# Larger per-expert slot capacity, with row gathers and scatters issued at a size chosen from the expert's token count

A Trainium2 kernel in raw Bass, reviewed for correctness before it was run.

## The reference

~~~python
import jax, jax.numpy as jnp
from jax import lax
import numpy as np
D_MODEL = 1024
BATCH = 1
SEQ = 512
DEPTH = 2
N_MIXERS = 2
N_POOL_LAYERS = (DEPTH + 1) // 2
N_SGU_LAYERS = DEPTH // 2
POOL_WINDOWS = (2, 4, 8, 16)
POOL_GROUPS = 4
POOL_WIDTH = D_MODEL
POOL_GROUP_DIM = POOL_WIDTH // POOL_GROUPS
SGU_CHUNK = 128
SGU_HEADS = 4
SGU_WIDTH = 2 * D_MODEL
SGU_HEAD_DIM = SGU_WIDTH // SGU_HEADS
N_EXPERTS = 64
TOP_K = 8
N_GROUPS = 8
TOPK_GROUPS = 4
EXPERT_DIM = D_MODEL // 4
SHARED_DIM = EXPERT_DIM
ROUTED_SCALE = 2.5
EXPERT_BLOCK = 128
DEEPNORM_ALPHA = (2 * DEPTH) ** 0.25
DEEPNORM_BETA = (8 * DEPTH) ** -0.25
LN_EPS = 1e-5
kernel_name = "hybrid_pool_sgu_moe_deepnorm"
def layer_norm(x, g, b):
    xf = x.astype(jnp.float32)
    mu = jnp.mean(xf, axis=-1, keepdims=True)
    xc = xf - mu
    var = jnp.mean(jnp.square(xc), axis=-1, keepdims=True)
    y = xc * lax.rsqrt(var + LN_EPS) * g.astype(jnp.float32) + b.astype(jnp.float32)
    return y.astype(x.dtype)
def pool_mixer(x, w_in, w_grp, scale, w_out):
    bsz, s, _ = x.shape
    z = (x @ w_in).astype(jnp.float32).reshape(bsz, s, POOL_GROUPS, POOL_GROUP_DIM)
    cs = jnp.cumsum(z, axis=1)
    t = jnp.arange(1, s + 1, dtype=jnp.float32)
    pooled = []
    for g, w in enumerate(POOL_WINDOWS):
        c = cs[:, :, g]
        prev = jnp.pad(c[:, : s - w], ((0, 0), (w, 0), (0, 0)))
        mean = (c - prev) / jnp.minimum(t, float(w))[None, :, None]
        pooled.append(mean - z[:, :, g])
    pooled = jnp.stack(pooled, axis=2)
    y = jnp.einsum('bsgc,gcd->bsgd', pooled, w_grp.astype(jnp.float32))
    y = y.reshape(bsz, s, POOL_WIDTH) * scale.astype(jnp.float32)
    return y.astype(x.dtype) @ w_out
def sgu_mixer(x, w_in, b_in, ln_g, ln_b, w_s, b_s, w_out):
    bsz, s, _ = x.shape
    h = jax.nn.gelu(x @ w_in + b_in)
    u, v = h[..., :SGU_WIDTH], h[..., SGU_WIDTH:]
    v = layer_norm(v, ln_g, ln_b)
    v = v.reshape(bsz, s // SGU_CHUNK, SGU_CHUNK, SGU_HEADS, SGU_HEAD_DIM)
    causal = jnp.tril(jnp.ones((SGU_CHUNK, SGU_CHUNK), dtype=w_s.dtype))
    ws = w_s * causal[None]
    sv = jnp.einsum('hij,bnjhc->bnihc', ws, v) + b_s.T[:, :, None]
    gated = u * sv.reshape(bsz, s, SGU_WIDTH)
    return gated @ w_out
def moe(x, w_router, router_bias, w_gate, w_up, w_down, sh_gate, sh_up, sh_down):
    bsz, s, d = x.shape
    n_tok = bsz * s
    xf = x.reshape(n_tok, d)
    scores = jax.nn.sigmoid((xf @ w_router).astype(jnp.float32))
    biased = scores + router_bias.astype(jnp.float32)
    grouped = biased.reshape(n_tok, N_GROUPS, N_EXPERTS // N_GROUPS)
    group_score = lax.top_k(grouped, 2)[0].sum(-1)
    _, top_groups = lax.top_k(group_score, TOPK_GROUPS)
    group_mask = jax.nn.one_hot(top_groups, N_GROUPS, dtype=jnp.float32).sum(1) > 0
    expert_mask = jnp.repeat(group_mask, N_EXPERTS // N_GROUPS, axis=1)
    masked = jnp.where(expert_mask, biased, -jnp.inf)
    _, idx = lax.top_k(masked, TOP_K)
    gate = jnp.take_along_axis(scores, idx, axis=1)
    gate = gate / jnp.sum(gate, axis=-1, keepdims=True) * ROUTED_SCALE
    n_assign = n_tok * TOP_K
    flat_e = idx.reshape(n_assign)
    flat_tok = jnp.repeat(jnp.arange(n_tok, dtype=jnp.int32), TOP_K)
    order = jnp.argsort(flat_e)
    sorted_e = flat_e[order]
    counts = jnp.bincount(flat_e, length=N_EXPERTS)
    starts = jnp.cumsum(counts) - counts
    padded = (counts + EXPERT_BLOCK - 1) // EXPERT_BLOCK * EXPERT_BLOCK
    padded_end = jnp.cumsum(padded)
    padded_start = padded_end - padded
    dest_sorted = (padded_start[sorted_e] + jnp.arange(n_assign, dtype=jnp.int32) - starts[sorted_e]).astype(jnp.int32)
    n_rows = n_assign + N_EXPERTS * EXPERT_BLOCK
    n_blocks = n_rows // EXPERT_BLOCK
    row_tok = jnp.zeros((n_rows,), jnp.int32).at[dest_sorted].set(flat_tok[order])
    block_start = jnp.arange(n_blocks, dtype=jnp.int32) * EXPERT_BLOCK
    block_e = jnp.minimum(jnp.searchsorted(padded_end, block_start, side='right'), N_EXPERTS - 1)
    def expert_block(args):
        tok, e = args
        xb = xf[tok]
        hb = jax.nn.silu(xb @ w_gate[e]) * (xb @ w_up[e])
        return hb @ w_down[e]
    rows = lax.map(expert_block, (row_tok.reshape(n_blocks, EXPERT_BLOCK), block_e))
    rows = rows.reshape(n_rows, d)
    dest = jnp.zeros((n_assign,), jnp.int32).at[order].set(dest_sorted)
    picked = rows[dest].reshape(n_tok, TOP_K, d).astype(jnp.float32)
    routed = jnp.einsum('tkd,tk->td', picked, gate)
    shared = (jax.nn.silu(xf @ sh_gate) * (xf @ sh_up)) @ sh_down
    return (routed.astype(x.dtype) + shared).reshape(bsz, s, d)
def setup_inputs(seed: int = 0) -> dict:
    key = jax.random.key(seed)
    keys = iter(jax.random.split(key, 32))
    def nrm(shape, scale):
        return jax.random.normal(next(keys), shape, jnp.float32) * scale
    beta = DEEPNORM_BETA
    return {
        "x": nrm((BATCH, SEQ, D_MODEL), 1.0),
        "pool_w_in": nrm((N_POOL_LAYERS, D_MODEL, POOL_WIDTH), D_MODEL ** -0.5),
        "pool_w_grp": nrm((N_POOL_LAYERS, POOL_GROUPS, POOL_GROUP_DIM, POOL_GROUP_DIM), POOL_GROUP_DIM ** -0.5),
        "pool_scale": 1.0 + nrm((N_POOL_LAYERS, POOL_WIDTH), 0.1),
        "pool_w_out": nrm((N_POOL_LAYERS, POOL_WIDTH, D_MODEL), beta * POOL_WIDTH ** -0.5),
        "sgu_w_in": nrm((N_SGU_LAYERS, D_MODEL, 2 * SGU_WIDTH), D_MODEL ** -0.5),
        "sgu_b_in": nrm((N_SGU_LAYERS, 2 * SGU_WIDTH), 0.02),
        "sgu_ln_g": 1.0 + nrm((N_SGU_LAYERS, SGU_WIDTH), 0.1),
        "sgu_ln_b": nrm((N_SGU_LAYERS, SGU_WIDTH), 0.02),
        "sgu_w_s": nrm((N_SGU_LAYERS, SGU_HEADS, SGU_CHUNK, SGU_CHUNK), SGU_CHUNK ** -0.5),
        "sgu_b_s": 1.0 + nrm((N_SGU_LAYERS, SGU_HEADS, SGU_CHUNK), 0.1),
        "sgu_w_out": nrm((N_SGU_LAYERS, SGU_WIDTH, D_MODEL), beta * SGU_WIDTH ** -0.5),
        "ln_mix_g": 1.0 + nrm((DEPTH, D_MODEL), 0.1),
        "ln_mix_b": nrm((DEPTH, D_MODEL), 0.02),
        "moe_w_router": nrm((DEPTH, D_MODEL, N_EXPERTS), D_MODEL ** -0.5),
        "moe_router_bias": nrm((DEPTH, N_EXPERTS), 0.01),
        "moe_w_gate": nrm((DEPTH, N_EXPERTS, D_MODEL, EXPERT_DIM), D_MODEL ** -0.5),
        "moe_w_up": nrm((DEPTH, N_EXPERTS, D_MODEL, EXPERT_DIM), D_MODEL ** -0.5),
        "moe_w_down": nrm((DEPTH, N_EXPERTS, EXPERT_DIM, D_MODEL), beta * EXPERT_DIM ** -0.5),
        "moe_sh_gate": nrm((DEPTH, D_MODEL, SHARED_DIM), D_MODEL ** -0.5),
        "moe_sh_up": nrm((DEPTH, D_MODEL, SHARED_DIM), D_MODEL ** -0.5),
        "moe_sh_down": nrm((DEPTH, SHARED_DIM, D_MODEL), beta * SHARED_DIM ** -0.5),
        "ln_ffn_g": 1.0 + nrm((DEPTH, D_MODEL), 0.1),
        "ln_ffn_b": nrm((DEPTH, D_MODEL), 0.02),
    }
def reference(x, pool_w_in, pool_w_grp, pool_scale, pool_w_out, sgu_w_in, sgu_b_in, sgu_ln_g, sgu_ln_b, sgu_w_s, sgu_b_s, sgu_w_out, ln_mix_g, ln_mix_b, moe_w_router, moe_router_bias, moe_w_gate, moe_w_up, moe_w_down, moe_sh_gate, moe_sh_up, moe_sh_down, ln_ffn_g, ln_ffn_b):
    for i in range(DEPTH):
        j = i // N_MIXERS
        if i % N_MIXERS == 0:
            mix = pool_mixer(x, pool_w_in[j], pool_w_grp[j], pool_scale[j], pool_w_out[j])
        else:
            mix = sgu_mixer(x, sgu_w_in[j], sgu_b_in[j], sgu_ln_g[j], sgu_ln_b[j], sgu_w_s[j], sgu_b_s[j], sgu_w_out[j])
        x = layer_norm(DEEPNORM_ALPHA * x + mix, ln_mix_g[i], ln_mix_b[i])
        ffn = moe(x, moe_w_router[i], moe_router_bias[i], moe_w_gate[i], moe_w_up[i], moe_w_down[i], moe_sh_gate[i], moe_sh_up[i], moe_sh_down[i])
        x = layer_norm(DEEPNORM_ALPHA * x + ffn, ln_ffn_g[i], ln_ffn_b[i])
    return x
_drawn_inputs = setup_inputs
def setup_inputs(seed=0):
    import zlib
    import numpy as np
    out = dict(_drawn_inputs(seed))
    spreads = {}
    factors = {'sgu_b_in': 3.479, 'sgu_ln_b': 4.292}
    for name, (base, spread) in spreads.items():
        noise = np.random.default_rng([zlib.crc32(name.encode()), seed]).standard_normal(out[name].shape)
        drawn = base * np.exp(spread * noise) if base else spread * noise
        out[name] = __import__('jax').numpy.asarray(drawn.astype(out[name].dtype))
    for name, factor in factors.items():
        out[name] = (out[name] * factor).astype(out[name].dtype)
    return out
~~~

## The kernel before

This version passed the check below.

Parts that the change does not touch are left out, as marked.

~~~python
from contextlib import ExitStack
import concourse.bass as bass
from concourse import mybir
ALU = mybir.AluOpType
ACT = mybir.ActivationFunctionType
AX = mybir.AxisListType
F32 = mybir.dt.float32
F32R = mybir.dt.float32r
U32 = mybir.dt.uint32
I32 = mybir.dt.int32
P = 128
BANK = 512
CAP = 80
RING = 12
AHEAD = 5
ROWS = 4
WAYS = 4
LATE = 8192
LN_EPS = 1e-5
ROUTED_SCALE = 2.5
WINDOWS = (2, 4, 8, 16)
def count(i, r, div=1, mul=1):
    return i * (mul // div) + mul * (r // div)
def wait(eng, sem, value):
    if isinstance(value, int) and value <= 0:
        return
    eng.wait_ge(sem, value)
def hybrid_trunk(nc, x, pool_w_in, pool_w_grp, pool_scale, pool_w_out, sgu_w_in, sgu_b_in, sgu_ln_g, sgu_ln_b,
                 sgu_w_s, sgu_b_s, sgu_w_out, ln_mix_g, ln_mix_b, moe_w_router, moe_router_bias, moe_w_gate,
                 moe_w_up, moe_w_down, moe_sh_gate, moe_sh_up, moe_sh_down, ln_ffn_g, ln_ffn_b, out):
    _, S, D = x.shape
    DEPTH, E, _, F = moe_w_gate.shape
    T = S // P
    K = D // P
    J = F // P
    TOP = 8
    NG = 8
    EG = E // NG
    TOPG = 4
    SW = sgu_w_in.shape[2] // 2
    KS = SW // P
    HEADS = sgu_w_s.shape[1]
    ALPHA = (2 * DEPTH) ** 0.25
    HALF = D // 2
    PASSES = -(-S // CAP)
    assert D == 1024 and S == 512 and F == 256 and E == 64 and SW == 2048 and RING == 3 * WAYS
    UNIT = 2 * D
    LAG = 4
    LAST_BODY = (E - AHEAD) // WAYS
    RAW = (3, 4, 5, 0, 1, 2)
    RAW_UNITS = (4 + 1 + 4, 8 + 8 + 8)
    GROUP_UNIT = 4
    OUT_UNITS = (4, 8)
    SPLITS = (8, 24)
    raw_at, moe_base, loaded = {}, [], [0] * RING
    for l in range(DEPTH):
        for m in range(RAW_UNITS[l]):
            loaded[RAW[m % len(RAW)]] += 1
            raw_at[l, m] = RAW[m % len(RAW)], 16 * loaded[RAW[m % len(RAW)]]
        moe_base.append(list(loaded))
        for u in range(3 * (E + 1)):
# ... lines 62 to 64 left out
    x1_dram = [nc.dram_tensor(f"mixed_rows_{l}", [S, D], F32, kind="Internal").ap() for l in range(DEPTH)]
    picked_dram = [nc.dram_tensor(f"picked_rows_{l}", [S * TOP, D], F32, kind="Internal").ap() for l in range(DEPTH)]
    with ExitStack() as ctx:
        def sb(name, shape, dt=F32):
            return ctx.enter_context(nc.sbuf_tensor(name, shape, dt))
        def sem(name):
            return ctx.enter_context(nc.semaphore(name))
        ps = [ctx.enter_context(nc.psum_tensor(f"ps{i}", [P, BANK], F32)) for i in range(8)]
        def alias(name, at, shape):
            return nc.alloc_sbuf_tensor_at(name, shape, F32R, offset=at)
        def next_place():
            return -(-nc.sbuf_base // 32) * 32
        ring_at = next_place()
        ring = sb("ring", [P, RING, UNIT])
# ... lines 79 to 90 left out
        sgu_cols = sb("sgu_cols", [P, 3, KS])
        token_idx = [sb(f"token_idx{i}", [P, 1], U32) for i in range(WAYS)]
        row_idx = [sb(f"row_idx{i}", [P, 1], U32) for i in range(WAYS)]
        eps = sb("eps", [P, 1])
        stats = sb("stats", [P, T, 4, 6])
        mv = sb("mv", [P, T, 2])
        std = sb("std", [P, T])
        rstd = sb("rstd", [P, T])
        counts_i = sb("counts_i", [P, E], I32)
        most_i = sb("most_i", [P, 1], I32)
        WORK = 18432
        work_at = next_place()
        work = sb("work", [P, WORK])
        def area(at, *dims):
# ... lines 105 to 108 left out
            v = work[:, at:at + n]
            if len(dims) == 2:
                v = v.rearrange("p (a b) -> p a b", a=dims[0])
            if len(dims) == 3:
                v = v.rearrange("p (a b c) -> p a b c", a=dims[0], b=dims[1])
            return v, at + n
        gain_shift, end = area(0, 2, D)
        ZP = 16 + S
# ... lines 117 to 120 left out
        yT_at, at = at, at + 2 * K * S
        edge, at = area(at, len(WINDOWS), 16)
        v_tok, at = area(0, T, SW)
        gT, at = area(at, KS, S)
# ... lines 125 to 128 left out
        ws_raw, _ = area(T * SW, HEADS, P)
        xg, at = area(end, WAYS, D)
        xgT, at = area(at, 2, K, CAP)
        sil, at = area(at, 2, J * CAP)
        hT, at = area(at, 2, J, CAP)
        y_at = at
        y_sb, at = area(at, WAYS, D)
        onehot, at = area(at, 2, T, CAP)
        slot_no, at = area(at, CAP)
# ... lines 138 to 142 left out
        assert 2 * WAYS >= 2 * ROWS
        rows = [v[:, 2 * n:2 * n + 2, :].rearrange("p k d -> p (k d)") for v in (xg, y_sb) for n in range(WAYS // 2)]
        end_rows = y_at + WAYS * D
        scores, r_at = area(y_at, T, E)
# ... lines 147 to 190 left out
        names = ("mix_ps mix_res "
                 "x1_stored table_ok shg_ps sh_sil_ok sh_h_ok shy_ps base_ok "
                 "o_w o_onehot o_idx_ps o_idx o_gath o_gathered o_t o_xgt_a o_xgt_b o_h o_silu o_hok o_y o_ya o_yb o_scat o_scattered o_done").split()
        L = [{n: sem(f"{n}_{l}") for n in names} for l in range(DEPTH)]
        onehot_ok, idx_ps, idx_ok, t_ps, xgt_a, xgt_b, h_ps, silu_ok, h_ok, y_ps, ya, yb = map(
            sem, ("onehot_ok", "idx_ps", "idx_ok", "t_ps", "xgt_a", "xgt_b", "h_ps", "silu_ok", "h_ok", "y_ps", "ya", "yb"))
        gathered = [sem(f"gathered{i}") for i in range(WAYS)]
        scattered = [sem(f"scattered{i}") for i in range(WAYS)]
        rows_in = [sem(f"rows_in{i}") for i in range(ROWS)]
        logit_ps, score_ok, chosen_ok, pos_ps, slots_ok, zeroed = map(
# ... lines 201 to 203 left out
        def expert_unit(l, i, r, k):
            u = 3 * (r + 1) + k
            place = u % RING
            return place, i * 4 + 16 * (moe_base[l][place] + u // RING + 1)
        def wait_split_used(eng, n):
            l, m = split_units[n]
# ... lines 210 to 220 left out
        def nth(l, i, r):
            return count(i, r) + l * E
        def uses(l, i, r):
            return count(i, r, WAYS, 16) + 16 + l * 16 * (E // WAYS)
        def wait_scattered(eng, l):
            for b in range(WAYS):
                eng.wait_ge(scattered[b], 16 * (E // WAYS) * (l + 1))
        def gate_up_view(place):
            return ring[:, place, :].rearrange("p (c f) -> p c f", c=K)
        def down_view(place):
            return ring[:, place, :].rearrange("p (j d) -> p j d", j=J)
        block = ctx.enter_context(nc.Block())
        @block.sync
        def _(sp):
# ... lines 235 to 251 left out
            def last_raw(l, place):
                return max(m for m in range(RAW_UNITS[l]) if raw_at[l, m][0] == place)
            def load(l, i, r, k, w):
                place, _ = expert_unit(l, 0, r, k)
                src = w[l, bass.ds(count(i, r), 1)].rearrange("o (p c) f -> p (o c f)", p=P)
                sp.dma_start(ring[:, place, :], src).then_inc(landed[place], 16)
            def load_gate_up(l, i, r):
# ... lines 259 to 264 left out
            def load_rows(l):
                wait_scattered(sp, l)
                sp.wait_ge(L[l]["o_done"], 1)
                picks = picked_dram[l].rearrange("(t p k) d -> t p (k d)", t=T, k=TOP)
                for n in range(T * TOP // 2):
                    g = l * T * TOP // 2 + n
# ... lines 271 to 274 left out
            EARLY = 3
            for l in range(DEPTH):
                s = L[l]
                for m, (kind, src) in enumerate(mixer_sources(l)):
                    if l > 0 and m == EARLY:
                        load_rows(l - 1)
                    place = raw_at[l, m][0]
                    if m >= len(RAW):
                        wait_raw_used(l, m - len(RAW))
                    elif l > 0:
                        sp.wait_ge(y_ps if place % 3 == 2 else h_ps, l * E - (WAYS - 1 if place >= 3 else 0))
# ... lines 286 to 312 left out
                for r in range(E - WAYS, E):
                    load_down(l, 0, r)
                    if r + 1 < E:
                        load_gate_up(l, 0, r + 1)
                sp.wait_ge(s["table_ok"], 2)
                n_most = sp.value_load(most_i[0:1, 0:1], min_val=0, max_val=S)
                with sp.If(n_most > CAP):
                    sp.wait_ge(y_ps, E * (l + 1))
                    with sp.Fori(0, E) as e:
                        n_e = sp.value_load(counts_i[0:1, bass.ds(e, 1)], min_val=0, max_val=S)
                        with sp.If(n_e > CAP):
                            for k, w in enumerate((moe_w_gate, moe_w_up, moe_w_down)):
                                src = w[l, bass.ds(e, 1)].rearrange("o (p c) f -> p (o c f)", p=P)
                                sp.dma_start(ring[:, k, :], src).then_inc(s["o_w"], 16)
                            sp.wait_ge(s["o_y"], e * (PASSES - 1) + (PASSES - 1))
                            sp.sem_inc(carrier, 1)
                        with sp.Else():
                            sp.sem_inc(s["o_w"], 48)
                            sp.nop()
                        sp.nop()
                with sp.Else():
                    sp.nop()
            load_rows(DEPTH - 1)
            for t in range(T):
                sp.wait_ge(norm_done, (2 * DEPTH - 1) * T + t + 1)
                sp.dma_start(out[0, t * P:(t + 1) * P, :], x_tok[:, t, :]).then_inc(out_stored, 16)
            sp.wait_ge(out_stored, 16 * T)
        @block.gpsimd
        def _(pool):
            gp = nc.gpsimd
            gp.memset(ident[:, :], 0.0).then_inc(const_step, 1)
            gp.memset(before[:, :], 1.0).then_inc(const_step, 1)
            gp.memset(lower[:, :, :], 1.0).then_inc(const_step, 1)
            gp.memset(ones[:, :], 1.0).then_inc(consts, 1)
            gp.memset(eps[:, :], LN_EPS).then_inc(consts, 1)
            gp.memset(z_pad[:, :, 0:16], 0.0).then_inc(consts, 1)
            gp.memset(win_a[:, 0:16], 0.0).then_inc(consts, 1)
            gp.memset(win_b[:, 0:16], 0.0).then_inc(consts, 1)
            pool.wait_ge(const_step, 3)
            gp.affine_select(out=ident[:, :], in_=ident[:, :], compare_op=ALU.not_equal, fill=1.0, base=0,
                             pattern=[[-1, P]], channel_multiplier=1).then_inc(consts, 1)
            gp.affine_select(out=before[:, :], in_=before[:, :], compare_op=ALU.is_gt, fill=0.0, base=0,
                             pattern=[[1, P]], channel_multiplier=-1).then_inc(consts, 1)
            gp.affine_select(out=lower[:, :, :], in_=lower[:, :, :], compare_op=ALU.is_gt, fill=0.0, base=0,
                             pattern=[[1, NG], [-1, NG]], channel_multiplier=0).then_inc(consts, 1)
            gp.iota(tok_id[:, :], pattern=[[P, T]], base=-LATE, channel_multiplier=1,
                    allow_small_or_imprecise_dtypes=True).then_inc(consts, 1)
            gp.iota(tok_row[:, :], pattern=[[P * TOP, T]], base=-LATE, channel_multiplier=TOP,
                    allow_small_or_imprecise_dtypes=True).then_inc(consts, 1)
            gp.iota(edge, pattern=[[0, len(WINDOWS)], [1, 16]], base=1, channel_multiplier=0,
                    allow_small_or_imprecise_dtypes=True).then_inc(consts, 1)
            passed = pool.alloc_register("passed")
            last_token = pool.to_reg(S - 1)
            last_row = pool.to_reg(S * TOP - 1)
            def load_gain_shift(g, b):
                pool.dma_start(gain_shift[:, 0, :], g.partition_broadcast(P)).then_inc(gain_in, 16)
                pool.dma_start(gain_shift[:, 1, :], b.partition_broadcast(P)).then_inc(gain_in, 16)
            def gather(l, i, r):
                g, b = nth(l, i, r), r % WAYS
                pool.wait_ge(idx_ok, g + 1)
                wait(pool, t_ps, g - WAYS + 1)
                pool.sem_inc(carrier, 1)
                pool.indirect_dma_start(
                    out=xg[0:CAP, b, :], out_offset=None, in_=x1_dram[l][:, :],
                    in_offset=bass.IndirectOffsetOnAxis(ap=token_idx[b][0:CAP, :], axis=0),
                    bounds_check=last_token, oob_is_err=False).then_inc(gathered[b], 16)
            def scatter(l, i, r):
                g, b = nth(l, i, r), r % WAYS
                pool.wait_ge(ya, g + 1)
                pool.wait_ge(yb, g + 1)
                pool.sem_inc(carrier, 1)
                pool.indirect_dma_start(
                    out=picked_dram[l][:, :],
                    out_offset=bass.IndirectOffsetOnAxis(ap=row_idx[b][0:CAP, :], axis=0),
                    in_=y_sb[0:CAP, b, :], in_offset=None,
                    bounds_check=last_row, oob_is_err=False).then_inc(scattered[b], 16)
            for l in range(DEPTH):
                s = L[l]
                if l == 0:
                    load_gain_shift(ln_mix_g[0], ln_mix_b[0])
                else:
                    pool.wait_ge(norm_done, (2 * l - 1) * T + T)
                    pool.dma_start(ws_raw, sgu_w_s[0].rearrange("h i j -> i h j")).then_inc(ws_in, 16)
                    pool.dma_start(bs_row.rearrange("p h i -> p (h i)"),
                                   sgu_b_s[0].rearrange("h i -> (h i)").partition_broadcast(P)).then_inc(ws_in, 16)
                    for u in range(8):
                        if u >= 2:
                            pool.wait_ge(v_add, T * (u - 1))
                        pool.dma_start(v_bias[:, u % 2, :], sgu_b_in[0, SW + u * 256:SW + (u + 1) * 256]
                                       .partition_broadcast(P)).then_inc(bias_in[u % 2], 16)
                        if u == 1:
                            pool.wait_ge(ws_in, 32)
                            gp.affine_select(out=ws_raw, in_=ws_raw, compare_op=ALU.is_ge, fill=0.0, base=0,
                                             pattern=[[0, HEADS], [-1, P]], channel_multiplier=1).then_inc(ws_cut, 1)
                    pool.wait_ge(s["mix_ps"], 2)
                    load_gain_shift(ln_mix_g[l], ln_mix_b[l])
                for t in range(T):
                    pool.wait_ge(norm_done, 2 * l * T + t + 1)
                    pool.dma_start(x1_dram[l][t * P:(t + 1) * P, :], x_tok[:, t, :]).then_inc(s["x1_stored"], 16)
                load_gain_shift(ln_ffn_g[l], ln_ffn_b[l])
                gp.memset(xg[:, :, :], 0.0).then_inc(zeroed, 1)
                gp.iota(slot_no, pattern=[[1, CAP]], base=0, channel_multiplier=0,
                        allow_small_or_imprecise_dtypes=True).then_inc(slots_ok, 1)
                pool.wait_ge(zeroed, l + 1)
                pool.wait_ge(s["x1_stored"], 16 * T)
                for i in range(-AHEAD, WAYS):
                    gather(l, 0, i + AHEAD)
                    if i >= 0:
                        scatter(l, 0, i)
                with pool.Fori(1, LAST_BODY) as body:
                    i = body * WAYS
                    for r in range(WAYS):
                        gather(l, i, r + AHEAD)
                        scatter(l, i, r)
                for i in range(LAST_BODY * WAYS, E):
                    if i + AHEAD < E:
                        gather(l, 0, i + AHEAD)
                    scatter(l, 0, i)
                n_most = pool.value_load(most_i[0:1, 0:1], min_val=0, max_val=S)
                with pool.If(n_most > CAP):
                    wait_scattered(pool, l)
                    pool.reg_mov(passed, 0)
                    with pool.Fori(0, E) as e:
                        n_e = pool.value_load(counts_i[0:1, bass.ds(e, 1)], min_val=0, max_val=S)
                        with pool.If(n_e > CAP):
                            for p in range(PASSES - 1):
                                q = e * (PASSES - 1) + p
                                pool.wait_ge(s["o_idx"], q + 1)
                                pool.sem_inc(carrier, 1)
                                pool.indirect_dma_start(
                                    out=xg[0:CAP, 0, :], out_offset=None, in_=x1_dram[l][:, :],
                                    in_offset=bass.IndirectOffsetOnAxis(ap=token_idx[0][0:CAP, :], axis=0),
                                    bounds_check=last_token, oob_is_err=False).then_inc(s["o_gath"], 16)
                                pool.reg_add(passed, passed, 16)
                                pool.wait_ge(s["o_gath"], pool.snap(passed))
                                pool.sem_inc(s["o_gathered"], 1)
                                pool.wait_ge(s["o_ya"], q + 1)
                                pool.wait_ge(s["o_yb"], q + 1)
                                pool.sem_inc(carrier, 1)
                                pool.indirect_dma_start(
                                    out=picked_dram[l][:, :],
                                    out_offset=bass.IndirectOffsetOnAxis(ap=row_idx[0][0:CAP, :], axis=0),
                                    in_=y_sb[0:CAP, 0, :], in_offset=None,
                                    bounds_check=last_row, oob_is_err=False).then_inc(s["o_scat"], 16)
                                pool.wait_ge(s["o_scat"], pool.snap(passed))
                                pool.sem_inc(s["o_scattered"], 1)
                        with pool.Else():
                            pool.sem_inc(s["o_gathered"], PASSES - 1)
                            pool.sem_inc(s["o_scattered"], PASSES - 1)
                        pool.nop()
                with pool.Else():
                    pool.nop()
                pool.sem_inc(s["o_done"], 1)
        @block.scalar
        def _(act):
# ... lines 468 to 482 left out
            SMALL_ALL = 16 * (5 + DEPTH)
# ... lines 484 to 514 left out
            def y_half(l, i, r):
                g, b = nth(l, i, r), r % WAYS
                act.wait_ge(y_ps, g + 1)
                act.wait_ge(idx_ok, g + 1)
                wait(act, scattered[b], uses(l, i, r) - 16)
                act.sem_inc(carrier, 1)
                sc.activation(y_sb[0:CAP, b, 0:HALF], ps[2][0:CAP, :], ACT.Copy,
                              scale=slots[0:CAP, bass.ds(count(i, r) * 3 + 2, 1)]).then_inc(ya, 1)
            for l in range(DEPTH):
                s = L[l]
# ... lines 525 to 593 left out
                for i in range(LAST_BODY * WAYS, E):
# ... lines 595 to 598 left out
                    y_half(l, 0, i)
                n_most = act.value_load(most_i[0:1, 0:1], min_val=0, max_val=S)
                with act.If(n_most > CAP):
                    with act.Fori(0, E) as e:
                        n_e = act.value_load(counts_i[0:1, bass.ds(e, 1)], min_val=0, max_val=S)
                        with act.If(n_e > CAP):
                            for p in range(PASSES - 1):
                                q = e * (PASSES - 1) + p
# ... lines 607 to 612 left out
                                act.sem_inc(carrier, 1)
                                sc.activation(y_sb[0:CAP, 0, 0:HALF], ps[2][0:CAP, :], ACT.Copy,
                                              scale=slots[0:CAP, bass.ds(e * 3 + 2, 1)]).then_inc(s["o_ya"], 1)
                                act.wait_ge(s["o_ya"], q + 1)
                                act.sem_inc(carrier, 1)
                        with act.Else():
                            act.sem_inc(s["o_xgt_a"], PASSES - 1)
                            act.sem_inc(s["o_silu"], PASSES - 1)
                            act.sem_inc(s["o_ya"], PASSES - 1)
                        act.nop()
                with act.Else():
                    act.nop()
                if l + 1 < DEPTH:
# ... lines 626 to 629 left out
        def _(dve):
# ... lines 631 to 636 left out
            def turn(q):
                for t in range(T):
# ... lines 639 to 644 left out
                    for half in range(2):
                        at = (slice(None), slice(4 * half, 4 * half + 4), slice(t * P, (t + 1) * P))
                        m = ve.tensor_tensor(xT_low[at], banks[half], xT_high[at].bitcast(F32), ALU.subtract)
                    m.then_inc(xT_b, 1)
# ... lines 649 to 668 left out
            def onehot_of(l, i, r):
                g = nth(l, i, r)
                wait(dve, idx_ps, g - 1)
                ve.tensor_tensor(onehot[:, r % 2, :, :], slot_no.unsqueeze(1).to_broadcast([P, T, CAP]),
                                 posm[:, :, bass.ds(count(i, r), 1)].to_broadcast([P, T, CAP]), ALU.is_equal
                                 ).then_inc(onehot_ok, 1)
            def indices(l, i, r):
                g = nth(l, i, r)
                dve.wait_ge(idx_ps, g + 1)
                wait(dve, t_ps, g - WAYS + 1)
                ve.tensor_scalar(token_idx[r % WAYS][0:CAP, :], ps[6][0:CAP, 0:1], float(LATE), None, ALU.add)
                ve.tensor_copy(slots[0:CAP, bass.ds(count(i, r) * 3, 3)], ps[6][0:CAP, 0:3]).then_inc(idx_ok, 1)
            def product(l, i, r):
                g = nth(l, i, r)
# ... lines 683 to 692 left out
            def y_half(l, i, r):
                g, e, b = nth(l, i, r), count(i, r), r % WAYS
                dve.wait_ge(idx_ok, g + 1)
                wait(dve, scattered[b], uses(l, i, r) - 16)
                ve.tensor_scalar(row_idx[b][0:CAP, :], slots[0:CAP, bass.ds(e * 3 + 1, 1)], float(LATE), None, ALU.add)
                dve.wait_ge(y_ps, g + 1)
                ve.tensor_scalar(y_sb[0:CAP, b, HALF:D], ps[3][0:CAP, :], slots[0:CAP, bass.ds(e * 3 + 2, 1)], None,
                                 ALU.mult).then_inc(yb, 1)
            def route(l):
# ... lines 702 to 714 left out
                link(ve.tensor_tensor(g_gt, g_gt, g_eq, ALU.add))
                link(ve.tensor_reduce(g_rank, g_gt, axis=AX.X, op=ALU.add))
                link(ve.tensor_scalar(g_sel, g_rank, TOPG - 0.5, None, ALU.is_lt))
                link(ve.tensor_scalar(g_pen, g_sel, -1.0, 1e30, ALU.add, ALU.mult))
                by_group = masked.rearrange("p t (g k) -> p t g k", g=NG)
# ... lines 720 to 729 left out
                link(ve.tensor_tensor(scores, scores, chosen, ALU.mult))
                link(ve.tensor_reduce(gsum, scores, axis=AX.X, op=ALU.add))
                link(ve.reciprocal(grec, gsum))
                link(ve.tensor_scalar(grec, grec, ROUTED_SCALE, None, ALU.mult))
                columns = table.rearrange("p t (e k) -> p t e k", k=3)
                link(ve.tensor_tensor(columns[:, :, :, 2], scores, grec.unsqueeze(2).to_broadcast([P, T, E]), ALU.mult))
# ... lines 736 to 748 left out
            def place_tokens(l):
# ... lines 750 to 752 left out
                link(ve.scalar_tensor_tensor(out=flat, in0=ps[6][:, 0:T * E], scalar=1.0,
                                             in1=chosen.rearrange("p t e -> p (t e)"), op0=ALU.add, op1=ALU.mult))
                link(ve.tensor_scalar(flat, flat, -1.0, None, ALU.add))
                link(ve.reduce_max(most, ps[6][:, T * E:(T + 1) * E], axis=AX.X))
                ve.tensor_copy(most_i[:, :], most).then_inc(s["table_ok"], 1)
                ve.tensor_copy(counts_i[:, :], ps[6][:, T * E:(T + 1) * E]).then_inc(s["table_ok"], 1)
            dve.wait_ge(consts, 11)
            link(ve.reciprocal(edge, edge))
# ... lines 761 to 763 left out
            for l in range(DEPTH):
# ... lines 765 to 889 left out
                for i in range(LAST_BODY * WAYS, E):
# ... lines 891 to 897 left out
                    y_half(l, 0, i)
                n_most = dve.value_load(most_i[0:1, 0:1], min_val=0, max_val=S)
                with dve.If(n_most > CAP):
                    wait_scattered(dve, l)
                    dve.wait_ge(ya, E * (l + 1))
                    with dve.Fori(0, E) as e:
                        n_e = dve.value_load(counts_i[0:1, bass.ds(e, 1)], min_val=0, max_val=S)
                        with dve.If(n_e > CAP):
                            for p in range(PASSES - 1):
                                q = e * (PASSES - 1) + p
                                ve.scalar_tensor_tensor(
                                    out=onehot[:, 0, :, :], in0=posm[:, :, bass.ds(e, 1)].to_broadcast([P, T, CAP]),
                                    scalar=-float((p + 1) * CAP),
                                    in1=slot_no.unsqueeze(1).to_broadcast([P, T, CAP]),
                                    op0=ALU.add, op1=ALU.is_equal).then_inc(s["o_onehot"], 1)
                                dve.wait_ge(s["o_idx_ps"], q + 1)
                                ve.tensor_scalar(token_idx[0][0:CAP, :], ps[6][0:CAP, 0:1], float(LATE), None, ALU.add)
                                ve.tensor_scalar(row_idx[0][0:CAP, :], ps[6][0:CAP, 1:2], float(LATE), None, ALU.add)
                                ve.tensor_copy(slots[0:CAP, bass.ds(e * 3, 3)], ps[6][0:CAP, 0:3]).then_inc(s["o_idx"], 1)
                                dve.wait_ge(s["o_t"], q + 1)
                                ve.tensor_copy(xgT[:, 0, 4:8, :],
# ... lines 919 to 923 left out
                                dve.wait_ge(s["o_idx"], q + 1)
                                ve.tensor_scalar(y_sb[0:CAP, 0, HALF:D], ps[3][0:CAP, :],
                                                 slots[0:CAP, bass.ds(e * 3 + 2, 1)], None, ALU.mult).then_inc(s["o_yb"], 1)
                                dve.wait_ge(s["o_scattered"], q + 1)
                                dve.sem_inc(carrier, 1)
                        with dve.Else():
                            dve.sem_inc(s["o_onehot"], PASSES - 1)
                            dve.sem_inc(s["o_idx"], PASSES - 1)
# ... lines 932 to 934 left out
                        dve.nop()
                with dve.Else():
                    dve.nop()
                if l + 1 < DEPTH:
# ... lines 939 to 953 left out
        def _(pe):
            te = nc.tensor
            def turn(q):
                for t in range(T):
# ... lines 958 to 962 left out
                    for c in range(K):
                        m = te.transpose(ps[2 * (t % 2) + c // 4][:, (c % 4) * P:(c % 4 + 1) * P],
                                         x_tok[:, t, bass.ds(c, P, step=K)], ident[:, :])
                    m.then_inc(x_turned, 1)
                pe.wait_ge(xT_a, q * T + T)
                pe.wait_ge(xT_b, q * T + T)
            def split_unit(l, m):
                n = split_no[l, m]
                pe.wait_ge(low_ok, n + 1)
                return w_high[n % 2], w_low[n % 2]
            def product3(out, left, right, first, last):
                te.matmul(out, left[0], right[0], start=first, stop=False)
                te.matmul(out, left[0], right[1], start=False, stop=False)
                return te.matmul(out, left[1], right[0], start=False, stop=last)
            def by_column(halves, at):
                return [w[:, :].rearrange("p (c f) -> p c f", c=K)[:, at[0], at[1]] for w in halves]
            def x_part(c, tokens):
                return xT_high[:, c, tokens], xT_low[:, c, tokens]
            def shared_unit(l, k):
                place, there = expert_unit(l, 0, -1, k)
                pe.wait_ge(landed[place], there)
                return place
            def token_list(l, i, r):
                g = nth(l, i, r)
                pe.wait_ge(onehot_ok, g + 1)
                wait(pe, idx_ok, g)
                for t in range(T):
                    m = te.matmul(ps[6][0:CAP, 0:3], onehot[:, r % 2, t, :], table[:, t, bass.ds(count(i, r) * 3, 3)],
                                  start=(t == 0), stop=(t == T - 1))
                m.then_inc(idx_ps, 1)
            def turn_rows(l, i, r):
                g, b = nth(l, i, r), r % WAYS
                pe.wait_ge(gathered[b], uses(l, i, r))
                wait(pe, xgt_a, g)
                wait(pe, xgt_b, g)
                for c in range(K):
                    m = te.transpose(ps[4 + c // 4][:, (c % 4) * CAP:(c % 4 + 1) * CAP],
                                     xg[0:CAP, b, bass.ds(c, P, step=K)], ident[0:CAP, 0:CAP])
                m.then_inc(t_ps, 1)
            def gate_up(l, i, r):
# ... lines 1003 to 1006 left out
                for k in range(2):
# ... lines 1008 to 1010 left out
                    for j in range(J):
                        for c in range(K):
                            m = te.matmul(ps[r % 2][:, (k * J + j) * CAP:(k * J + j + 1) * CAP],
                                          w[:, c, bass.ds(j, P, step=J)], xgT[:, r % 2, c, :],
                                          start=(c == 0), stop=(c == K - 1))
                m.then_inc(h_ps, 1)
# ... lines 1017 to 1030 left out
            for l in range(DEPTH):
# ... lines 1032 to 1105 left out
                def mixed(k, t):
                    if l == 0:
                        return yT_high[:, k, t * P:(t + 1) * P], yT_low[:, k, t * P:(t + 1) * P]
                    return gT_high[:, k, t * P:(t + 1) * P], gT_low[:, t, k * P:(k + 1) * P]
                def out_product(q, w, t, h):
                    for kk in range(2):
                        k = 2 * q + kk
                        cols = slice(kk * D + h * HALF, kk * D + (h + 1) * HALF)
                        m = product3(ps[2 * t + h][:, :], mixed(k, t), (w[0][:, cols], w[1][:, cols]),
                                     k == 0, k == 2 * OUT_UNITS[l] - 1)
                    return m
                first = RAW_UNITS[l] - OUT_UNITS[l]
                for q in range(OUT_UNITS[l] - 2):
# ... lines 1119 to 1138 left out
                for k in range(2):
                    w = gate_up_view(shared_unit(l, k))
                    for j in range(J):
                        for c in range(K):
                            m = te.matmul(ps[2 * k + j][:, :], w[:, c, bass.ds(j, P, step=J)], xT[:, c, :],
                                          start=(c == 0), stop=(c == K - 1))
                    m.then_inc(s["shg_ps"], 1)
# ... lines 1146 to 1156 left out
                for t in range(T):
                    for h in range(2):
# ... lines 1159 to 1164 left out
                        m.then_inc(s["shy_ps"], 1)
                pe.wait_ge(s["table_ok"], 2)
                pe.wait_ge(s["base_ok"], 2 * T)
                for i in range(-AHEAD, WAYS):
# ... lines 1169 to 1182 left out
                for i in range(LAST_BODY * WAYS, E):
# ... lines 1184 to 1189 left out
                    down(l, 0, i)
                n_most = pe.value_load(most_i[0:1, 0:1], min_val=0, max_val=S)
                with pe.If(n_most > CAP):
                    with pe.Fori(0, E) as e:
                        n_e = pe.value_load(counts_i[0:1, bass.ds(e, 1)], min_val=0, max_val=S)
                        with pe.If(n_e > CAP):
                            pe.wait_ge(s["o_w"], e * 48 + 48)
                            for p in range(PASSES - 1):
                                q = e * (PASSES - 1) + p
                                pe.wait_ge(s["o_onehot"], q + 1)
                                for t in range(T):
                                    m = te.matmul(ps[6][0:CAP, 0:3], onehot[:, 0, t, :], table[:, t, bass.ds(e * 3, 3)],
                                                  start=(t == 0), stop=(t == T - 1))
                                m.then_inc(s["o_idx_ps"], 1)
                                pe.wait_ge(s["o_gathered"], q + 1)
                                for c in range(K):
                                    m = te.transpose(ps[4 + c // 4][:, (c % 4) * CAP:(c % 4 + 1) * CAP],
                                                     xg[0:CAP, 0, bass.ds(c, P, step=K)], ident[0:CAP, 0:CAP])
                                m.then_inc(s["o_t"], 1)
                                pe.wait_ge(s["o_xgt_a"], q + 1)
                                pe.wait_ge(s["o_xgt_b"], q + 1)
                                for k in range(2):
                                    w = gate_up_view(k)
                                    for j in range(J):
                                        for c in range(K):
                                            m = te.matmul(ps[0][:, (k * J + j) * CAP:(k * J + j + 1) * CAP],
                                                          w[:, c, bass.ds(j, P, step=J)], xgT[:, 0, c, :],
                                                          start=(c == 0), stop=(c == K - 1))
                                m.then_inc(s["o_h"], 1)
# ... lines 1219 to 1226 left out
                                pe.wait_ge(s["o_yb"], q + 1)
                        with pe.Else():
                            pe.sem_inc(s["o_idx_ps"], PASSES - 1)
                            pe.sem_inc(s["o_t"], PASSES - 1)
# ... lines 1231 to 1235 left out
_INS = ["x", "pool_w_in", "pool_w_grp", "pool_scale", "pool_w_out", "sgu_w_in", "sgu_b_in", "sgu_ln_g", "sgu_ln_b",
        "sgu_w_s", "sgu_b_s", "sgu_w_out", "ln_mix_g", "ln_mix_b", "moe_w_router", "moe_router_bias", "moe_w_gate",
        "moe_w_up", "moe_w_down", "moe_sh_gate", "moe_sh_up", "moe_sh_down", "ln_ffn_g", "ln_ffn_b"]
def kernel(**inputs):
# ... lines 1240 to 1245 left out
    for name in _INS:
        a = _np.ascontiguousarray(inputs[name])
        arrays[f"in_{name}_dram"] = a
        args.append(nc.dram_tensor(f"in_{name}_dram", a.shape, _mybir.dt.from_np(a.dtype), kind="ExternalInput").ap())
    args.append(nc.dram_tensor("out_0_dram", tuple(inputs["x"].shape), _mybir.dt.float32, kind="ExternalOutput").ap())
# ... lines 1251 to 1254 left out
~~~

## The change

The change raises the slots per expert from 80 to 112, so that fewer experts need the overflow passes. To avoid moving 112 rows for a lightly loaded expert, the Pool engine reads the expert's count from `counts_i`. It then issues the indirect gather or scatter over 64, 80 or 112 slots through nested `If`/`Else` branches. A wait on `table_ok` is added so that the counts are in place before the first read.

~~~diff
--- before.py
+++ after.py
@@ -9,10 +9,11 @@
 U32 = mybir.dt.uint32
 I32 = mybir.dt.int32
 P = 128
 BANK = 512
-CAP = 80
+CAP = 112
 RING = 12
+SIZES = (64, 80, CAP)
 AHEAD = 5
 ROWS = 4
 WAYS = 4
 LATE = 8192
@@ -366,27 +367,41 @@
             last_row = pool.to_reg(S * TOP - 1)
             def load_gain_shift(g, b):
                 pool.dma_start(gain_shift[:, 0, :], g.partition_broadcast(P)).then_inc(gain_in, 16)
                 pool.dma_start(gain_shift[:, 1, :], b.partition_broadcast(P)).then_inc(gain_in, 16)
+            def by_size(l, i, r, move, sizes=SIZES, n_e=None):
+                if n_e is None:
+                    n_e = pool.value_load(counts_i[0:1, bass.ds(count(i, r), 1)], min_val=0, max_val=S)
+                if len(sizes) == 1:
+                    move(sizes[0])
+                    return
+                with pool.If(n_e > sizes[0]):
+                    by_size(l, i, r, move, sizes[1:], n_e)
+                with pool.Else():
+                    move(sizes[0])
             def gather(l, i, r):
                 g, b = nth(l, i, r), r % WAYS
                 pool.wait_ge(idx_ok, g + 1)
                 wait(pool, t_ps, g - WAYS + 1)
                 pool.sem_inc(carrier, 1)
-                pool.indirect_dma_start(
-                    out=xg[0:CAP, b, :], out_offset=None, in_=x1_dram[l][:, :],
-                    in_offset=bass.IndirectOffsetOnAxis(ap=token_idx[b][0:CAP, :], axis=0),
-                    bounds_check=last_token, oob_is_err=False).then_inc(gathered[b], 16)
+                def move(n):
+                    pool.indirect_dma_start(
+                        out=xg[0:n, b, :], out_offset=None, in_=x1_dram[l][:, :],
+                        in_offset=bass.IndirectOffsetOnAxis(ap=token_idx[b][0:n, :], axis=0),
+                        bounds_check=last_token, oob_is_err=False).then_inc(gathered[b], 16)
+                by_size(l, i, r, move)
             def scatter(l, i, r):
                 g, b = nth(l, i, r), r % WAYS
                 pool.wait_ge(ya, g + 1)
                 pool.wait_ge(yb, g + 1)
                 pool.sem_inc(carrier, 1)
-                pool.indirect_dma_start(
-                    out=picked_dram[l][:, :],
-                    out_offset=bass.IndirectOffsetOnAxis(ap=row_idx[b][0:CAP, :], axis=0),
-                    in_=y_sb[0:CAP, b, :], in_offset=None,
-                    bounds_check=last_row, oob_is_err=False).then_inc(scattered[b], 16)
+                def move(n):
+                    pool.indirect_dma_start(
+                        out=picked_dram[l][:, :],
+                        out_offset=bass.IndirectOffsetOnAxis(ap=row_idx[b][0:n, :], axis=0),
+                        in_=y_sb[0:n, b, :], in_offset=None,
+                        bounds_check=last_row, oob_is_err=False).then_inc(scattered[b], 16)
+                by_size(l, i, r, move)
             for l in range(DEPTH):
                 s = L[l]
                 if l == 0:
                     load_gain_shift(ln_mix_g[0], ln_mix_b[0])
@@ -414,8 +429,9 @@
                 gp.iota(slot_no, pattern=[[1, CAP]], base=0, channel_multiplier=0,
                         allow_small_or_imprecise_dtypes=True).then_inc(slots_ok, 1)
                 pool.wait_ge(zeroed, l + 1)
                 pool.wait_ge(s["x1_stored"], 16 * T)
+                pool.wait_ge(s["table_ok"], 2)
                 for i in range(-AHEAD, WAYS):
                     gather(l, 0, i + AHEAD)
                     if i >= 0:
                         scatter(l, 0, i)
~~~

## The check

The check is the build for the chip, then a run in the instruction-level simulator with its race detector on. The run must end, and the outputs must be finite and agree with the reference within bounds. The ways it can end:

A. it passes
B. a data race: two accesses to the same memory (SBUF, PSUM or DRAM) that nothing orders, a PSUM bank conflict among them
C. a semaphore race: a wait that different increments can meet, or an increment or clear that is not ordered with a wait and can change what the wait sees
D. deadlock or hang: instructions wait on each other for ever, whether the build finds the cycle, the simulator stops, or the run times out
E. NaN or inf turns up in an output or on the way
F. wrong values: finite, but they differ from the reference by more than the check allows
G. a read of memory that was never written or still holds another tile's data, or an access out of bounds
H. the build refuses the kernel: no space, an operand or instruction that the hardware rules do not allow, or a check of the builder such as low-precision accumulation
I. the chip stops the program with an error

## The review, before the run

**Counts read by Pool.** DVE writes `counts_i` and ends with `.then_inc(s["table_ok"], 1)`, the second of two increments. Pool now has `pool.wait_ge(s["table_ok"], 2)` before the first gather. Nothing that produces `table_ok` needs a later Pool action, because `zeroed`, `slots_ok` and `x1_stored` all come earlier. There is no cycle.

Layer 1 rewrites `counts_i`. Pool's layer-0 reads precede `sem_inc(s["o_done"], 1)`. `load_rows` waits for `o_done`, and DVE reaches layer 1's routing only through those rows. The write after read is ordered.

**Semaphore counts.** Each path through `by_size` runs `move` exactly once: n ≤ 64 gives 64, 65 to 80 gives 80, and above 80 gives 112. `gathered[b]` and `scattered[b]` still rise by 16 per use. That matches `uses(l, i, r)` and the total `16 * (E // WAYS) * (l + 1)`.

**Indices.** `count(i, r)` is the expert number. The loop runs `body` from 1 to 13, so the largest gather index is 52 + 8 = 60. The tail guards with `i + AHEAD < E`.

**Rows not moved.** A slot at or past n_e has a zero one-hot column. Its token and row index therefore become `LATE` = 8192, and the bounds check drops them. Since n ≥ min(n_e, 112), the shorter DMA omits only slots that would have been dropped anyway.

PE still reads `xg[0:CAP, b]`. Partitions past n hold the memset over all 128 partitions or an older gather. Both are finite, and both are ordered through `zeroed`, Pool's program order and `gathered[b]`. Their gate is zero and they are never scattered. A later gather into the same `b` still waits for `t_ps`, and `y_half` still waits for `scattered[b]`.

**PSUM shapes.** Gate and up products need 4·112 = 448 columns and the transposes need 448. Both fit the 512 fp32 columns of a bank (the Trainium skill, "PSUM — Partial Sum Buffer"). Down uses `ps[2][0:112, 0:512]` and `ps[3]`. The token list is `[112, 3]`. All partition counts are at most 128.

**SBUF space.** In `work`, `xg` ends at 6144, `xgT` at 7936, `sil` at 8384 and `hT` at 8832. `y_sb` then ends at 12928, `onehot` at 13824 and `slot_no` at 13936. The total grows by 1056 words against `WORK` = 18432. That leaves 4496 words for the few areas allocated after `slot_no`, whose lines are left out. Later areas follow `at`, and `rows`, `end_rows` and `scores` follow `y_at`.

Moving these areas over mixer buffers is safe. The slot iota and the `xg` memset follow the mixer's `norm_done`. Layer 1's `ws_raw` load follows the last norm of layer 0.

**Overflow path.** `PASSES` becomes 5. Offsets of (p+1)·112 with one base pass cover 560 slots, enough for 512. The visible `q` counts and the per-pass `Else` compensations use `PASSES - 1`. All engines branch on the same `most_i > CAP`.

**Control flow.** Values used inside the branches are Python constants or registers set before the loops (`last_token`, `last_row`). `n_e` is loaded before the branch that uses it. Indirect DMAs inside `If` already existed in the overflow path, as did nested `If`/`Else`.

**Least trust.** The build of `by_size` itself. It makes 13 + 8 + 11 = 32 `value_load` calls per layer on Pool, 64 in all, where there were four. If their registers are never released, the build could run out.

The dynamic loop now also ends on an `Else`, where earlier loops ending in a branch had a trailing `pool.nop()`. The loop's own counter and branch should still fill that block. The remaining doubt is a space assertion in a left-out line.

**Numerics.** Arithmetic per assigned token is unchanged. Only padding columns are added.

Chances: A 70%, B 4%, C 2%, D 3%, E 1%, F 5%, G 2%, H 12%, I 1%.

Forecast: A.

## The result

The version passed the check.

## Which parts matter

Each of these was run through the same check:

- the change without its part at lines 375 to 378 (from `pool.indirect_dma_start(`) of the kernel before: passed the check
- the change without its part at lines 384 to 388 (from `pool.indirect_dma_start(`) of the kernel before: passed the check
- the change without its part at lines 418 to 418 (from `for i in range(-AHEAD, WAYS):`) of the kernel before: passed the check

## Why

The version passed, so every claim about a slip below is reasoned from the code and not run.

**Which rows may be skipped.** A slot at or past `n_e` matches no position. Its one-hot column is zero, so the DVE's `float(LATE), None, ALU.add` leaves 8192 as both indices. That exceeds `last_token` (511) and `last_row` (4095), and `oob_is_err=False` drops the row.

`by_size` issues 64 rows for counts up to 64, 80 rows up to 80 and 112 above. It never issues fewer than min(n_e, 112), so only rows that would have been dropped are left out.

Putting the gather back to a fixed `CAP` passed, and so did putting the scatter back. Neither side's sizing alone is needed for right values. Both put back together was not run.

Had `SIZES` ended at 80 while `CAP` was 112, tokens in slots 80 to 111 would have had no row written in `picked_dram`. The overflow passes start at slot 112 and would not have filled them.

**Rows still read but not gathered.** PE transposes `xg[0:CAP, b, ...]` whatever the size. `gp.memset(xg[:, :, :], 0.0)` covers all 128 partitions, and Pool waits on `zeroed` before the first gather. The remaining rows hold zeros or an older gather. Their results are scaled by a zero gate and are not scattered. With a memset of only 64 rows, the rows above would have held whatever that part of `work` held before, which the lines shown do not settle.

**Semaphore counts.** Each path calls `move` once, so each use adds 16. Gathers number 9 + 13·4 + 3 = 64 per layer, and scatters 4 + 13·4 + 8 = 64. With four ways this gives 256 per semaphore, which is what `uses` and `wait_scattered` expect. The Trainium skill ("DMA: Bandwidth & Descriptors") says a DMA issued from GpSimd posts its increments on all 16 engines whatever its shape, so 64, 80 and 112 rows count alike. Without the `Else`, a small expert would have left PE waiting on `gathered[b]`.

**Reading `counts_i`.** The new `pool.wait_ge(s["table_ok"], 2)` orders the read, but the run without it passed. A longer chain already does the work:
- PE runs `pe.wait_ge(s["table_ok"], 2)` before its expert loop.
- The token lists increment `idx_ps`, and DVE's `indices` wait for that and increment `idx_ok`.
- `gather` runs `pool.wait_ge(idx_ok, g + 1)` before the load in `by_size`.

A scatter comes later still, behind `ya` and `yb`. Moving the load above the `idx_ok` wait would have made the new wait necessary.

**Space.** The gate and up products and the transposes each use 4·112 = 448 of a bank's 512 fp32 columns. A capacity of 129 would need 516, and would also exceed 128 partitions. In `work`, the areas through `slot_no` end at 13936 of 18432 words, and the build accepted the whole layout.

**Not settled.** No run shows which of the three sizes were taken, nor whether any expert exceeded 112 and entered the overflow passes. Nothing shown measures whether the smaller moves save time.

## On a chip

The race detector speaks only for the branches that these inputs took, so a chip run with other expert counts could enter a size or an overflow pass that no run above is shown to have used. This rests on the code, where every branch depends on `counts_i` and `most_i`; no chip run or timing is shown.

## The review in hindsight

The forecast was right. The deciding step was that "the shorter DMA omits only slots that would have been dropped anyway", together with "Each path through `by_size` runs `move` exactly once". The two runs with one side at a fixed size agree with the first of these.

There is one omission, and it is not an error. Under "Counts read by Pool" the review gave the new `table_ok` wait as what orders the read, which it does, and looked no further. The run without that wait passed. The lines `pe.wait_ge(s["table_ok"], 2)`, `dve.wait_ge(idx_ps, g + 1)` and `pool.wait_ge(idx_ok, g + 1)` already form the ordering, and all three could be read beforehand.

The largest doubt, 12% on a refused build, rested on registers running out over 64 added `value_load` calls and on a space assertion in a left-out line. No line shown settled either; the build accepted the kernel.

## What to carry to other kernels

When a fixed-size transfer becomes one of several sizes, check that every branch issues it once with the same increment, that each size covers the counts that select it, and that the largest size equals the capacity the rest of the kernel assumes. Then find who still reads the full extent, and what finite data fills the part no longer moved. Before crediting a new wait with an ordering, trace whether an existing chain already provides it; here the run without the wait passed.
